# A change to a kernel

A Trainium2 kernel in raw Bass. Each change is traced through the code before it is run; then its result is given, and at the end why.

## The inputs

From the reference program:

~~~python
D_MODEL = 1024
BATCH = 1
SEQ = 256
DEPTH = 1
N_MEM = 256
EPS = 1e-6
S5_WIDTH = D_MODEL // 2
S5_GROUP = 16
S5_GROUPS = S5_WIDTH // S5_GROUP
S5_STATE = 64
DT_MIN = 1e-3
DT_MAX = 1e-1
M_WIDTH = D_MODEL // 2
M_HEADS = 4
M_HEAD_DIM = M_WIDTH // M_HEADS
M_CONV = 4
M_CHUNK = 128
X_HEADS = 4
X_HEAD_DIM = D_MODEL // X_HEADS
D_FF = ((8 * D_MODEL // 3 + 255) // 256) * 256
FFN_CONV = 3
IN_WIDTHS = (S5_WIDTH, M_WIDTH, M_WIDTH, M_WIDTH, M_WIDTH, M_HEADS, M_HEADS, 2 * D_MODEL)
IN_WIDTH = sum(IN_WIDTHS)
DEPTH_2 = 2
Q_BLOCK = 128
LN_EPS = 1e-5
RMS_EPS = 1e-5
N_BUCKETS = 32
MAX_DISTANCE = 2048
N_BIAS_COLS = 16
A_HEADS = 4
A_QK = 64
A_V = 128
B_PAIRS = ((128, 1), (512, 4), (2048, 16))
B_HEADS = 4
B_DIM = 64
C_HEADS = 8
C_KV_GROUPS = 2
C_DIM = 64
CMP_LEN = 32
CMP_STRIDE = 16
CMP_HIDDEN = 256
SLC_BLOCK = 64
SLC_TOP_N = 16
SLC_Q_CHUNK = 32
WIN_SIZE = 512
D_HEADS = 8
D_Q_LORA = 384
D_KV_LORA = 256
D_NOPE = 64
D_ROPE = 32
D_V = 64
ROPE_THETA = 10000.0
CONV_W = 3
def setup_inputs(seed=0):
    out = dict(first_inputs(seed))
    for name, value in second_inputs(seed + 1).items():
        if name != "x":
            out[name + "_2"] = value
    return out
def setup_inputs(seed=0):
    import zlib
    import numpy as np
    out = dict(_drawn_inputs(seed))
    spreads = {}
    factors = {'s5_lam_re': 64.0,
     's5_lam_im': 41.72,
     's5_b_re': 60.504,
     's5_b_im': 59.528,
     's5_c_re': 58.384,
     's5_c_im': 59.496,
     's5_log_dt': 43.184,
     's5_b_glu': 8.0,
     'm_conv_b': 8.0,
     'm_b_i': 8.0,
     'm_norm_g': 4.997,
     'b_gate': 8.0,
     'x_norm_g': 8.0,
     'mem_norm_g': 8.0,
     'f_norm_g': 3.629,
     'f_conv_b': 7.372,
     'ev_lambda_2': 3.395,
     'ev_subln_2': 8.0,
     'od_cmp_pe_2': 8.0,
     'od_q_norm_2': 8.0,
     'od_kv_norm_2': 8.0,
     'ffn_conv_b_2': 8.0}
    for name, (base, spread) in spreads.items():
        noise = np.random.default_rng([zlib.crc32(name.encode()), seed]).standard_normal(out[name].shape)
        drawn = base * np.exp(spread * noise) if base else spread * noise
        out[name] = jnp.asarray(drawn.astype(out[name].dtype))
    for name, factor in factors.items():
        out[name] = (out[name] * factor).astype(out[name].dtype)
    return out
~~~

## The kernel

This version passes the check below. Parts that the changes do not touch are left out, as marked.

~~~python
# ... lines 1 to 3 stand in the diff
from concourse import mybir
F32 = mybir.dt.float32
F32R = mybir.dt.float32r
BF16 = mybir.dt.bfloat16
I32 = mybir.dt.int32
ACT = mybir.ActivationFunctionType
ALU = mybir.AluOpType
AX = mybir.AxisListType
P = 128
SEQ, D, NT, KD = 256, 1024, 2, 8
H4, DH = 4, 128
S5N = 16
FF = 2816
FT = FF // P
FI = FT // 2
RING = 6
RAW = 3
SLOT = 2048
NEG = -1.0e30
RMS_EPS_1, RMS_EPS_2, LN_EPS = 1e-6, 1e-5, 1e-5
ALPHA = 4.0 ** 0.25
LAM_INIT = 0.8 - 0.6 * math.exp(0.0)
NCMP = 15
NCLS = 21
WAY_OUT = (0, 1, 3, 2)
REV = 383
TAIL = (4, 5, 6, 7)
C_ID, C_FLIP, C_TRI, C_ONE, C_MASK, C_HALF, C_ROPE, C_END = 0, 128, 256, 384, 512, 640, 642, 706
VECS = [
    [("mix_norm_g", 8), ("x_norm_g", 8), ("mem_norm_g", 8), ("f_norm_g", 8), ("m_conv_w", 32), ("m_conv_b", 8),
     ("s5_b_glu", 4), ("s5_d", 4), ("m_norm_g", 4), ("b_gate", 16), ("ev_subln_2", 1), ("od_q_norm_2", 3),
     ("od_kv_norm_2", 2)],
    [("s5_lam_re", 16), ("s5_lam_im", 16), ("od_cmp_pe_2", 32), ("f_conv_b", 44)],
# ... lines 37 to 58 left out
def shaped(a, dims):
# ... lines 60 to 62 left out
    return a.rearrange(f"p ({' '.join(names)}) -> p {' '.join(names)}", **dict(zip(names[1:], dims[1:])))
class Kernel:
    def __init__(self, nc, ins, out):
        self.nc, self.I, self.out = nc, ins, out
        self.T, self.A, self.V, self.G, self.S = nc.tensor, nc.scalar, nc.vector, nc.gpsimd, nc.sync
# ... lines 68 to 108 left out
        for name, at, dims in (("w0", 18480, [2, SLOT]), ("w1", 4096, [2, SLOT]), ("w2", 27752, [2, SLOT]), ("w3", 8192, [2, SLOT]), ("yS", 29800, [2, 4, SEQ]),
                               ("yG", 13312, [2, 4, SEQ]), ("yM", 10240, [2, 4, SEQ]), ("M", 0, [2, KD, SEQ])):
# ... lines 111 to 118 left out
        self.ps = self.ctx.enter_context(nc.psum_tensor("ps", [P, 8, 512], F32))
# ... lines 120 to 132 left out
    def cols(self, name, n):
        for b, vs in enumerate(VECS):
# ... lines 135 to 153 left out
    def take(self, *banks):
        for b in banks:
            if self.bank_free[b] is not None:
                self.T.wait_ge(*self.bank_free[b])
                self.bank_free[b] = None
    def filled(self, mm, b, also=(), by=None):
# ... lines 160 to 178 left out
    def act_rms(self, src, dst, scratch, ss, second=None):
        A = self.A
        self.a1(A.activation(scratch, src[:, 0, :], ACT.Square, accum_out=ss[:, 0:1]))
        if second is not None:
# ... lines 183 to 185 left out
        if dst is not None:
            A.wait_ge(*self.s_rstd.next("A"))
            self.done(A, A.activation(dst[:, 0, :], src[:, 0, :], ACT.Copy, scale=ss[:, 0:1]), self.s_xa)
# ... lines 189 to 210 left out
    def pe_transposes(self, src, kt=KD, banks=TAIL):
        T, out = self.T, []
        for k0 in range(0, kt, 2):
            b = self.next_bank(banks)
            self.take(b)
            for kk in range(min(2, kt - k0)):
# ... lines 217 to 221 left out
    def act_drain_gain(self, fills, dst, gain, kt=KD):
        A = self.A
        for i, k0 in enumerate(range(0, kt, 2)):
# ... lines 225 to 227 left out
            n = min(2, kt - k0)
            for kk in range(n):
                src = self.ps[:, fills[i][0], kk * SEQ:(kk + 1) * SEQ]
                ins = A.activation(dst[:, k0 + kk, :], src, ACT.Copy, scale=self.col(gain, k0 + kk))
# ... lines 232 to 235 left out
    def dve_drain_gain(self, fills, dst, gain, kt=KD):
        V = self.V
        for i, k0 in enumerate(range(0, kt, 2)):
# ... lines 239 to 241 left out
            n = min(2, kt - k0)
# ... lines 243 to 249 left out
    def dve_drain_plain(self, fills, dst, kt=KD):
        V = self.V
        for i, k0 in enumerate(range(0, kt, 2)):
# ... lines 253 to 257 left out
    def block1_memory(self):
# ... lines 259 to 264 left out
        self.qk, self.dg, self.E, self.ST = p(8192, 8, SEQ), p(10240, 8, P), p(11264, 8, P), p(12288, 8, P)
# ... lines 266 to 284 left out
    def early_units(self):
        I = self.I
# ... lines 287 to 306 left out
        self.place1 = dict(zip(self.split1, (0, 1, 2, 0, 1, 2, 0, 1, 3)))
        self.before1 = {29: 26, 30: 26, 31: 28, 32: 29, 33: 30, 34: 31, 35: 31}
    def sync_loads(self):
        S, I = self.S, self.I
        S.dma_start(self.X[:, 0, :], I["x"][0, 0:P]).then_inc(*self.s_x0.inc(16))
        S.dma_start(self.X[:, 1, :], I["x"][0, P:2 * P]).then_inc(*self.s_x1.inc(16))
        S.dma_start(self.cst[:, :], I["cst"]).then_inc(*self.s_cst.inc(16))
# ... lines 314 to 329 left out
        for b, vs in enumerate(VECS):
            r = 0
            for name, k in vs:
                src = flat[name] if name in flat else chunk(I[name][0])
                eng = S if n % 2 else self.A
# ... lines 335 to 337 left out
        S.dma_start(self.ld2[0:S5N, :], I["s5_log_dt"][0].rearrange("(n g) -> n g", g=2)).then_inc(*self.s_vec.inc(16))
        self.sync_ring(0)
        S.wait_ge(*self.s_vec.last())
    def sync_block1(self):
        S, I = self.S, self.I
        for u in range(1, 7):
            self.sync_ring(u)
        S.dma_start(self.MEM, I["mem"][0].rearrange("(t p) d -> p t d", p=P)).then_inc(*self.s_mem.inc(16))
# ... lines 346 to 348 left out
        _, _, _, _, k, per, _ = self.eu[u]
        return shaped(self.ring[:, u % RING, 0:k * per], (k, per))
    def sync_ring(self, u):
        kind, w, c0, _, k, per, n = self.eu[u]
        s = u % RING
        if u - RING in self.split1:
            self.S.wait_ge(*self.split1_done(u - RING))
        elif u >= RING:
            self.S.wait_ge(*self.full(self.eu_fills[u - RING][-1]))
        src = w.rearrange("(k p) n -> p k n", p=P)[:, :, c0:c0 + per]
        self.S.dma_start(self.ring_view(u), src).then_inc(*self.s_ring[s].inc(16))
    def pe_unit(self, u, ready=None):
        T = self.T
        kind, _, _, xT, k, per, n = self.eu[u]
# ... lines 363 to 371 left out
        for hh in range(halves):
            b = self.next_bank()
            self.take(b)
            for j in range(2):
                o = self.ps[:, b, j * n:(j + 1) * n]
                for kk in range(k):
                    if ready is not None and j == 0 and kk % 2 == 0:
                        T.wait_ge(*ready[kk // 2])
                    for q, (w, x) in enumerate(pairs):
# ... lines 381 to 410 left out
    def unit_bank(self, u, hh=0):
# ... lines 412 to 414 left out
    def pe_block1(self):
        T, ps = self.T, self.ps
# ... lines 417 to 422 left out
        for b, r in enumerate(VROWS):
# ... lines 424 to 456 left out
        self.ym_fills = self.pe_transposes(self.h8.rearrange("p (c h) d -> p c (h d)", c=2), kt=4)
# ... lines 458 to 486 left out
    def pe_out1(self):
        T, self.out_fills = self.T, {}
        for t in range(NT):
            for j, u in enumerate((33, 34, 35)):
# ... lines 491 to 495 left out
                for kk in range(KD):
                    if t == 1 and j == 2 and kk == KD // 2:
                        self.pe_turned(0)
                    for q, (w, x) in enumerate(((0, 0), (1, 0), (0, 1))):
# ... lines 500 to 507 left out
        T, ps = self.T, self.ps
# ... lines 509 to 517 left out
        T, ps = self.T, self.ps
# ... lines 519 to 524 left out
    def pe_s5_in(self, c4):
        self.take(0, 1, 2, 3)
        for i in range(2):
            for m in range(4):
                mm = self.T.matmul(self.ps[:, m, i * 256:i * 256 + 256], self.BT[i][32 * m:32 * m + 32, c4, :],
                                   self.uT[32 * m:32 * m + 32, c4, :], start=True, stop=True, tile_position=(32 * m, 0))
        self.bu_fills.append(self.filled(mm, 3, also=(0, 1, 2)))
    def pe_s5_out(self, c4):
        T = self.T
# ... lines 534 to 536 left out
        for i in range(2):
            for m in range(4):
                mm = T.matmul(self.ps[32 * m:32 * m + 32, b, 0:256], self.Cs[i][:, 4 * c4 + m, :], self.W5[5 + i][:, m, :],
                              start=i == 0, stop=i == 1, tile_position=(0, 32 * m))
        self.s5y_fills.append(self.filled(mm, b))
    def pe_mlstm_sums(self):
        T, ps = self.T, self.ps
# ... lines 544 to 550 left out
        T, ps = self.T, self.ps
# ... lines 552 to 556 left out
    def pe_mlstm_scores(self):
        T, ps, m = self.T, self.ps, self.mls
        self.qT, self.kT = self.qk[:, 0:4, :], self.qk[:, 4:8, :]
# ... lines 560 to 573 left out
        T, ps = self.T, self.ps
# ... lines 575 to 587 left out
        T, ps = self.T, self.ps
# ... lines 589 to 607 left out
    def act_block1(self):
        A = self.A
        ps = self.ps
# ... lines 611 to 647 left out
        self.act_drain_gain(self.ym_fills, self.yM, "m_norm_g", kt=4)
# ... lines 649 to 669 left out
        for hh in range(2):
# ... lines 671 to 674 left out
            self.a1(A.activation(sg[:, m, :], bank[:, 0, :], ACT.Sigmoid, bias=self.col("s5_b_glu", m)))
            self.drain(A, A.activation(sg[:, m + 1, :], bank[:, 1, :], ACT.Sigmoid, bias=self.col("s5_b_glu", m + 1)), f)
        for hh in range(2):
# ... lines 678 to 691 left out
    def act_fill_unit(self, u):
        A = self.A
        f = self.eu_fills[u][0]
        bank = self.unit_bank(u)
# ... lines 696 to 703 left out
        elif u < 19:
            m = 2 * (u - 11)
            A.wait_ge(*self.full(f))
            self.a1(A.activation(self.gates[:, m, :], bank[:, 0, :], ACT.Sigmoid, bias=self.col("b_gate", m)))
            self.drain(A, A.activation(self.gates[:, m + 1, :], bank[:, 1, :], ACT.Sigmoid, bias=self.col("b_gate", m + 1)), f)
# ... lines 709 to 713 left out
    def act_mlstm_decay(self):
# ... lines 715 to 717 left out
        self.a1(A.activation(self.lse, self.lse, ACT.Exp, scale=-1.0))
        self.done(A, A.activation(self.lse, self.lse, ACT.Ln, bias=1.0), m["lse"])
    def act_mlstm_exp(self):
# ... lines 721 to 725 left out
        self.a1(A.activation(self.em, self.em, ACT.Exp, scale=-1.0))
        self.done(A, A.activation(self.wst, self.wst, ACT.Exp), m["wexp"])
    def act_silu(self, i):
        A, m = self.A, self.mls
        A.wait_ge(*m["conv"].next("A"))
        self.done(A, A.activation(self.qk[:, i, :], self.qk[:, i, :], ACT.Silu), m["silu"])
# ... lines 732 to 735 left out
    def dve_block1(self):
        V, ps = self.V, self.ps
# ... lines 738 to 741 left out
        for b, r in enumerate(VROWS):
# ... lines 743 to 773 left out
        self.dve_drain_gain(self.ym_fills, self.yM, "m_norm_g", kt=4)
# ... lines 775 to 784 left out
        for hh in range(2):
# ... lines 786 to 788 left out
        for hh in range(2):
# ... lines 790 to 871 left out
    def dve_s5_c_halves(self):
        v = self.V
        v.wait_ge(*self.s_s5in.at(8 * 16))
        half = bc(bc(self.cst[:, C_HALF:C_HALF + 2], 2, [P, 2, 64]), 1, [P, 4, 2, 64])
        self.v1(v.tensor_tensor(self.Cn[0], self.Cn[0], half, ALU.mult))
        self.done(v, v.tensor_tensor(self.Cn[1], self.Cn[1], half, ALU.mult), self.s5sem["cn"])
# ... lines 878 to 883 left out
        v, v1, ps = self.V, self.v1, self.ps
# ... lines 885 to 895 left out
    def dve_s5_scan(self, c4):
# ... lines 897 to 899 left out
        br, bi = (self.ps[:, 0:4, i * 256:i * 256 + 256] for i in range(2))
# ... lines 901 to 905 left out
        v1(v.tensor_tensor(zr, br, Tr, ALU.mult))
# ... lines 907 to 909 left out
        self.drain(v, v.tensor_tensor(t1, br, Ti, ALU.mult), f)
# ... lines 911 to 939 left out
        v, v1, m, ps = self.V, self.v1, self.mls, self.ps
# ... lines 941 to 947 left out
    def dve_gates_max(self):
        v, v1, m, ps = self.V, self.v1, self.mls, self.ps
# ... lines 950 to 952 left out
        amax, rm, mp, E = self.amax, self.rm, self.mp, self.E
# ... lines 954 to 957 left out
        v1(v.memset(mp[:, 0:4], 0.0))
        v1(v.tensor_tensor(mp[:, 4:8], amax, self.gtot[:, 0:4], ALU.add))
        v1(v.tensor_tensor(rm, rm, mp, ALU.max))
        self.done(v, v.tensor_tensor(E, E, bc(rm, 2, [P, 8, P]), ALU.subtract), m["e"])
        v1(v.tensor_tensor(self.iw, mp, rm, ALU.subtract))
        v1(v.tensor_tensor(self.em, self.bcum, rm, ALU.add))
        self.done(v, v.tensor_tensor(self.wst, self.a8[:, 0:4], amax, ALU.subtract), m["wst"])
    def dve_conv_qk(self, i):
        v, v1, qk, qkp = self.V, self.v1, self.qk, self.qkp
# ... lines 967 to 969 left out
        v1(v.tensor_scalar(qk[:, i, :], qkp[:, i, 0:SEQ], self.col("m_conv_w", i), self.col("m_conv_b", i), ALU.mult, ALU.add))
        for j in range(1, 4):
            ins = v.scalar_tensor_tensor(qk[:, i, :], qkp[:, i, j:j + SEQ], self.col("m_conv_w", 8 * j + i), qk[:, i, :],
# ... lines 973 to 978 left out
        v, v1, m, ps = self.V, self.v1, self.mls, self.ps
# ... lines 980 to 988 left out
    def dve_mlstm_values(self):
        v, v1, m, ps = self.V, self.v1, self.mls, self.ps
        pair = lambda b: ps[:, b, 0:264].rearrange("p (h d) -> p h d", h=2)[:, :, 0:129]
        v.wait_ge(*self.full(self.c_fill))
        v1(v.tensor_copy(self.C[:, 0:2, 0:129], pair(2)))
        self.drain(v, v.tensor_copy(self.C[:, 2:4, 0:129], pair(3)), self.c_fill)
        N, T = self.N, self.Tn
        for g in range(4):
            v.wait_ge(*self.full(self.n_fills[g]))
            self.drain(v, v.tensor_copy(N[:, 2 * g:2 * g + 2, 0:129], pair(g)), self.n_fills[g])
        for g in range(2):
            f = self.i_fills[g]
            v.wait_ge(*self.full(f))
            self.drain(v, v.tensor_tensor(T[:, 2 * g:2 * g + 2, 0:129], pair(f[0]), bc(self.iw[:, 4 + 2 * g:6 + 2 * g], 2, [P, 2, 129]), ALU.mult), f)
# ... lines 1003 to 1016 left out
    def pool_block1(self):
        G, I = self.G, self.I
        for b in self.Bf:
            self.g1(G.memset(b, 0.0))
        for i, name in enumerate(("s5_b_re", "s5_b_im")):
# ... lines 1022 to 1024 left out
        for i, name in enumerate(("s5_c_re", "s5_c_im")):
# ... lines 1026 to 1058 left out
    def block1(self):
# ... lines 1060 to 1073 left out
        self.amax, self.rm, self.mp = self.sm(4), self.sm(8), self.sm(8)
# ... lines 1075 to 1089 left out
        for at in (4096, 8192, 12288, 16384):
# ... lines 1091 to 1096 left out
    def late_units(self):
        I = self.I
        self.lu = lu = []
        def unit(w, c0, k=KD, per=256, split=True):
            lu.append(((k, per), lambda v: [(v, w.rearrange("(k p) n -> p k n", p=P)[:, :, c0:c0 + per])], 1, split))
            return len(lu) - 1
        def ffn(w_up, w_down, first, then=()):
            up, down = w_up.rearrange("(k p) n -> p k n", p=P), w_down.rearrange("(k p) n -> p k n", p=P)
            at, then = {}, list(then)
            def add(n, i):
                if n == "d":
                    lu.append(((2, D), lambda v: [(v, down[:, 2 * i:2 * i + 2, :])], 1, True))
                else:
                    c0 = 256 * (i + FI * (first if n == "a" else 1 - first))
                    lu.append(((KD, 256), lambda v: [(v, up[:, :, c0:c0 + 256])], 1, True))
# ... lines 1112 to 1131 left out
        at = {}
# ... lines 1133 to 1156 left out
        def keys(i):
            lu.append(((KD, 256), lambda v, c0=768 + 128 * i: [
                (v[:, :, 128 * b:128 * b + 128], wk[:, :, c0 + 256 * b:c0 + 128 + 256 * b]) for b in range(2)], 2, True))
            self.u_k.append(len(lu) - 1)
        def compress(i):
            kv, half = divmod(i, 2)
            w1 = I["od_cmp_w1_2"][0, kv].rearrange("(j p) n -> p j n", p=P)
            lu.append(((8, 256), lambda v: [(v, w1[:, 8 * half:8 * half + 8, :])], 1, False))
# ... lines 1165 to 1170 left out
        keys(0)
        compress(1)
        keys(1)
# ... lines 1174 to 1178 left out
        at = {c: unit(I["od_w_out_2"][0], c * 256) for c in WAY_OUT[1:]}
# ... lines 1180 to 1193 left out
        self.turn = {u: i for i, u in enumerate(turns)}
        self.aside, self.before = {}, {}
# ... lines 1196 to 1202 left out
        sums, n_split, kept = [0] * RAW, 0, []
        for u, (_, _, n, split) in enumerate(lu):
# ... lines 1205 to 1228 left out
    def sync_unit(self, u):
        S = self.S
        if u >= RAW:
            if self.lu[u - RAW][3]:
                S.wait_ge(*self.s_lo.at(2 * self.split_no[u - RAW] + 2))
            else:
                S.wait_ge(*self.unit_done(u - RAW))
        for dst, src in self.lu[u][1](self.raw_view(u)):
            S.dma_start(dst, src).then_inc(*self.s_raw[u % RAW].inc(16))
    def act_split(self, u):
# ... lines 1239 to 1243 left out
        if self.before.get(u) is not None:
# ... lines 1245 to 1267 left out
    def pe_ready(self, ready, tiles, kk):
        for t in tiles:
            i = 2 * t + kk // 4
            if ready[i] is not None:
                self.T.wait_ge(*ready[i])
                ready[i] = None
    def pe_late(self, u, kind, xT, ready=None, between=None, bank=None):
        T = self.T
# ... lines 1276 to 1287 left out
        for hh in range(halves):
            b = self.next_bank() if bank is None else bank
            self.take(b)
            for j in range(2):
                o = self.ps[:, b, j * 256:(j + 1) * 256]
                if j and between is not None:
                    between()
                for kk in range(k):
                    if ready is not None:
                        self.pe_ready(ready, range(NT) if kind == "F" else (j,), kk)
                    for q, (w, x) in enumerate(pairs):
# ... lines 1299 to 1314 left out
        bank = self.bank2(fill)
# ... lines 1316 to 1319 left out
        T = self.T
# ... lines 1321 to 1358 left out
    def act_parts(self, fills, free, gain=None):
        A = self.A
        if free is not None:
            A.wait_ge(*free)
        for i, f in enumerate(fills):
            hi = self.hTr[:, 0, 2 * i:2 * i + 2, :]
            A.wait_ge(*self.full(f))
            if gain is None:
                self.done(A, A.copy(hi, self.bank2(f)), self.s_hhi)
            else:
                bank = self.bank2(f)
                self.a1(A.activation(hi[:, 0, :], bank[:, 0, :], ACT.Copy, scale=self.col(gain, 2 * i)))
                self.done(A, A.activation(hi[:, 1, :], bank[:, 1, :], ACT.Copy, scale=self.col(gain, 2 * i + 1)), self.s_hhi)
    def dve_parts(self, fills, gain=None):
        V = self.V
        for i, f in enumerate(fills):
# ... lines 1375 to 1377 left out
            if gain is None:
# ... lines 1379 to 1387 left out
    def dve_stats(self, c, xs, tiles=range(NT)):
# ... lines 1389 to 1415 left out
    def pe_ffn(self, then=None):
        T = self.T
# ... lines 1418 to 1434 left out
        self.pe_down_last(then is None)
        return hf
    def pe_first(self, units, n, turn_at=4):
        T, fills = self.T, []
        xh, xl = self.hparts
        for t in range(NT):
            for j, u in enumerate(units):
# ... lines 1442 to 1445 left out
                for kk in range(KD):
# ... lines 1447 to 1449 left out
                    for q, (w, x) in enumerate(((wh, xh), (wl, xh), (wh, xl))):
# ... lines 1451 to 1461 left out
        T = self.T
# ... lines 1463 to 1470 left out
    def pe_up(self, n, i, half=None):
        T, u = self.T, self.ff[n, i]
# ... lines 1473 to 1476 left out
        for m in range(2) if half is None else (half,):
            for kk in range(KD):
                for q, (w, x) in enumerate(((wh, xh), (wh, xl), (wl, xh))):
                    mm = T.matmul(self.ps[:, b, m * 256:m * 256 + 256], w[:, kk, m * P:(m + 1) * P], x[:, kk, :],
                                  start=kk == 0 and q == 0, stop=kk == KD - 1 and q == 2)
        if half != 0:
            self.ff_fills[n, i] = self.filled(mm, b, by=self.s_unit)
    def pe_down(self, i):
        T = self.T
# ... lines 1486 to 1491 left out
    def pe_down_bank(self, i, tt, hf, stop=False):
        wh, wl = (shaped(a, (2, D)) for a in self.parts_of(self.ff["d", i]))
        gh, gl = self.gTr[:, i % 2, 0], self.gTr[:, i % 2, 1]
        for m in range(2):
            for q, (g, w) in enumerate(((gh, wh), (gh, wl), (gl, wh))):
# ... lines 1497 to 1500 left out
        T, i = self.T, FI - 1
# ... lines 1502 to 1517 left out
    def act_ffn(self, cols, out):
        self.act_freed(out[WAY_OUT[1]])
        self.act_freed(out[WAY_OUT[3]])
        for j, f in enumerate(self.up_fills):
# ... lines 1522 to 1537 left out
    def act_conv(self, n, i, cols):
# ... lines 1539 to 1542 left out
        bank = self.bank2(f)
        for m in range(2):
            ins = A.activation(y[:, m, :], bank[:, m, :], ACT.Identity, bias=cols("b", n, 2 * i + m), scale=cols(2, n, 2 * i + m))
# ... lines 1546 to 1581 left out
        bank = self.bank2(f)
# ... lines 1583 to 1592 left out
        if self.ff_kind == 1:
            self.dve_conv("b", i, cols)
    def dve_gate(self, i):
        V, p = self.V, i % 2
        y, g, fb = self.y[p], self.g32[p], self.ff_fills["b", i]
        V.wait_ge(*self.s_gelu.next("V"))
        if self.ff_kind == 1:
            self.done(V, V.tensor_tensor(g, y[0], y[1], ALU.mult), self.s_prod)
        else:
            V.wait_ge(*self.full(fb))
            ins = V.tensor_tensor(g, y[0], self.bank2(fb), ALU.mult)
            self.drain(V, ins, fb)
        V.wait_ge(*self.s_ghi.next("V"))
        self.done(V, V.tensor_tensor(self.gTr[:, p, 1], g, self.gTr[:, p, 0].bitcast(F32), ALU.subtract), self.s_g)
    def new_attention(self, groups):
        self.att = groups
        self.sc = [self.place(self.att_at + i * 1024, 1024) for i in range(2)]
        self.pt = [self.place(self.att_at + 2048 + i * 1024, 1024) for i in range(2)]
        self.nm, self.dn = ([self.sm(8) for _ in range(4)] for _ in range(2))
    def scores(self, i):
        return self.ps[:, 2 * (i % 2):2 * (i % 2) + 2, :].rearrange("p a n -> p (a n)")
    def pe_attention(self, quarters, start=0):
        n = len(self.att)
        for i in range(start, n + 1):
            if i < n:
                self.pe_turn(i)
            if i + 2 < n:
                self.pe_scores(i + 2)
            if i > start:
                self.pe_values(i - 1)
            for q, b in quarters.get(i, ()):
                self.pe_y(q, b)
    def pe_scores(self, i):
# ... lines 1626 to 1634 stand in the diff
        self.T.wait_ge(*self.drained(g["s"]))
        g["t"] = []
        for b0 in range(0, len(bl), 4):
            bank = 4 + b0 // 4
            self.take(bank)
            for j, (c0, w) in enumerate(bl[b0:b0 + 4]):
                mm = self.T.transpose(self.ps[0:w, bank, j * P:(j + 1) * P], self.sc[i % 2][:, c0:c0 + w], self.ident)
            g["t"].append(self.filled(mm, bank))
    def pe_values(self, i):
        g, p = self.att[i], i % 2
        kw = g["blocks"][0][1]
        self.take(6 + p)
        self.pe_wait_drained(g["t"])
        for c0, n, terms in g["pv"]:
            for kk, (b, r) in enumerate(terms):
                mm = self.T.matmul(self.ps[:, 6 + p, c0:c0 + n], self.pt[p][0:kw, b * P:(b + 1) * P], r,
                                   start=kk == 0, stop=kk == len(terms) - 1)
        g["o"] = self.filled(mm, 6 + p)
    def act_attention(self, quarters, start=0, also={}):
        n = len(self.att)
        for i in range(start, n + 1):
            if i < n:
                self.act_turned(i)
            if i + 1 < n:
                self.act_exp(i + 1)
            if i in also:
                also[i]()
            for q in quarters.get(i, ()):
                self.act_y(q)
    def act_turned(self, i):
        self.turned(self.A, self.A.copy, i, 0)
    def dve_turned(self, i):
# ... lines 1667 to 1676 left out
    def act_exp(self, i):
# ... lines 1678 to 1681 left out
        if g["whole"]:
            c0, w = g["segs"][0]
            all_ = slice(c0, c0 + w * len(g["segs"]))
            self.drain(A, A.activation(self.sc[p][:, all_], self.sc[p][:, all_], ACT.Exp), g["s"])
            return
        src, scale = (self.scores(i), g["scale"]) if g["bias"] is None else (self.sc[p], 1.0)
        for j, (c0, w) in enumerate(g["segs"]):
            ins = A.activation(self.sc[p][:, c0:c0 + w], src[:, c0:c0 + w], ACT.Exp, bias=self.nm[b][:, j:j + 1], scale=scale,
# ... lines 1690 to 1709 left out
    def by_segment(self, g, a):
        c0, w = g["segs"][0]
        ns = len(g["segs"])
        return a[:, c0:c0 + w * ns].rearrange("p (s w) -> p s w", s=ns)
    def dve_max(self, i):
        V, g, p = self.V, self.att[i], i % 2
        V.wait_ge(*self.full(g["s"]))
        if i >= 2:
            V.wait_ge(*self.full(self.att[i - 2]["t"][-1]))
        src = self.scores(i)
        if g["bias"] is not None:
            for o, s, b in g["bias"](src, self.sc[p]):
                self.v1(V.scalar_tensor_tensor(o, s, g["scale"], b, ALU.mult, ALU.add))
            src = self.sc[p]
        ns = len(g["segs"])
        nm = self.nm[i % 4][:, 0:ns]
        ins = V.tensor_reduce(nm, self.by_segment(g, src), AX.X, ALU.max, negate=True)
        if g["clamp"]:
            self.v1(ins)
            ins = V.tensor_scalar(nm, nm, -NEG * 0.1, None, ALU.min)
        if g["bias"] is None:
            self.v1(ins)
            ins = V.tensor_scalar(nm, nm, g["scale"], None, ALU.mult)
        if g["whole"]:
            self.v1(ins)
            rows = self.by_segment(g, src)
            ins = V.tensor_tensor(rows, rows, bc(nm, 2, list(rows.shape)), ALU.add)
        self.done(V, ins, self.s_max)
    def dve_sum(self, i):
        V, g = self.V, self.att[i]
        V.wait_ge(*self.drained(g["s"]))
        self.v1(V.tensor_reduce(self.dn[i % 4][:, 0:len(g["segs"])], self.by_segment(g, self.sc[i % 2]), AX.X, ALU.add))
    def dve_out(self, i):
        V, g, p = self.V, self.att[i], i % 2
        d = self.dn[i % 4][:, 0:len(g["segs"])]
        V.wait_ge(*self.drained(g["s"]))
        if g["clamp"]:
            self.v1(V.tensor_scalar(d, d, 1.0, None, ALU.max))
        self.v1(V.reciprocal(d, d))
        V.wait_ge(*self.full(g["o"]))
# ... lines 1750 to 1767 stand in the diff
        base = self.bt_at
        self.BTl = self.place(base, NCLS, 256)
        self.oh, self.tb, self.brow = self.place(base, 4, 384), self.place(base + 1536, 32), self.place(base + 1600, 4, 384)
    def dve_bias_table(self):
        self.v1(self.V.memset(self.tb[:, 0:NCLS], 0.0))
        self.done(self.V, self.V.memset(self.tb[32:33, 0:NCLS], NEG), self.s_tb)
    def sync_bias_table(self):
        S, rb = self.S, self.I["rel_bias_2"]
        S.wait_ge(*self.s_tb.at(1))
        S.dma_start(self.oh[0:33, :, :], self.I["oh"]).then_inc(*self.s_oh.inc(16))
        S.dma_start(self.tb[0:32, 0:8], rb[:, 0:8]).then_inc(*self.s_oh.inc(16))
        S.dma_start(self.tb[0:32, 9:21], rb[:, 4:16]).then_inc(*self.s_oh.inc(16))
    def pe_bias_rows(self):
        self.T.wait_ge(*self.s_oh.at(48))
        self.brow_fills = []
        for c, (c0, w) in enumerate(self.CLS):
            self.take(c)
            mm = self.T.matmul(self.ps[0:w, c, 0:384], self.tb[0:33, c0:c0 + w], self.oh[0:33, c, :], start=True, stop=True)
            self.brow_fills.append(self.filled(mm, c))
    def dve_bias_rows(self):
        for c, (c0, w) in enumerate(self.CLS):
            f = self.brow_fills[c]
            self.V.wait_ge(*self.full(f))
            self.drain(self.V, self.V.tensor_copy(self.brow[0:w, c, :], self.ps[0:w, c, 0:384][:, ::-1]), f)
    def sync_bias_rows(self):
        for c, (c0, w) in enumerate(self.CLS):
            self.S.wait_ge(*self.drained(self.brow_fills[c]))
            self.S.dma_start(self.I["scratch"][c0:c0 + w, :], self.brow[0:w, c, :]).then_inc(*self.s_brow.inc(16))
    def pool_bias_rows(self):
        scr = self.I["scratch"]
        self.G.wait_ge(*self.s_brow.at(64))
        for h in range(NCLS):
# ... lines 1800 to 1803 left out
    def pe_way_out(self, units, last):
        T, order = self.T, [units[c] for c in WAY_OUT]
        xh, xl = self.hparts
        self.out_fills = {}
        for t, j in ((None, 0), *((t, j) for t in range(NT) for j in (1, 2, 3))):
# ... lines 1809 to 1813 left out
            for tt in range(NT) if t is None else (t,):
                o = self.ps[:, b, 256 * tt:256 * tt + 256] if t is None else self.ps[:, b, 0:256]
                for kk in range(k):
                    if t is None and tt == 0 and kk == 4:
# ... lines 1818 to 1821 left out
                    for q, (w, x) in enumerate(((wh, xh), (wl, xh), (wh, xl))):
# ... lines 1823 to 1826 left out
    def dve_add_tile(self, c, f, t, alpha=None):
# ... lines 1828 to 1830 left out
        if alpha is None:
# ... lines 1832 to 1835 left out
    def dve_add_half(self, b, alpha=None):
# ... lines 1837 to 1839 left out
        if alpha is None:
# ... lines 1841 to 1867 left out
    def dve_add_chunk(self, c, f, alpha=None):
        V, xs = self.V, self.X[:, :, c * 256:(c + 1) * 256]
        V.wait_ge(*self.full(f))
        if alpha is None:
# ... lines 1872 to 1875 left out
    def cross_attention(self):
# ... lines 1877 to 1887 left out
        T = self.T
# ... lines 1889 to 1908 left out
        S = self.S
        S.wait_ge(*self.split1_done(32))
# ... lines 1911 to 2016 left out
        self.dve_rms_quarters(1, sq2, ss_f, self.X, self.rowsb[:, 0, :], self.s_final)
        self.dve_quarter(ef, 2)
        self.dve_quarter(ef, 3)
        G = self.G
        G.wait_ge(*self.s5sem["merged"].at(4))
        G.dma_start(xrow, self.I["x_norm_g"][0].partition_broadcast(P)).then_inc(*self.s_xrow.inc(16))
        self.pool_bias_rows()
        G.dma_start(self.place(20480, 4, 64), self.I["ev_lambda_2"][0].partition_broadcast(P)).then_inc(*self.s_lp.inc(16))
        self.G.wait_ge(*self.full(self.att[-1]["s"]))
        self.pool_rows(1, self.I["f_norm_g"][0])
        self.pool_rows(0, self.I["final_norm_g"])
    def cross_group(self, t, hp, qT, y):
        def out(ps, ri, f):
            o = y[:, t, hp * 512:hp * 512 + 512].rearrange("p (h d) -> p h d", h=2)
            self.drain(self.V, self.V.tensor_tensor(o, ps.rearrange("p (h d) -> p h d", h=2), bc(ri, 2, [P, 2, 256]), ALU.mult), f)
        h0 = 2 * hp
        return self.group(
            1 / 16, None,
            [(j * 256, 256, [qT[:, 2 * (h0 + j) + k, t * P:(t + 1) * P] for k in range(2)],
              [self.kX[:, 2 * (h0 + j) + k, :] for k in range(2)]) for j in range(2)],
            [(0, 256), (256, 256)], [(b * P, P) for b in range(4)],
            [(j * 256, 256, [(2 * j + kt, self.vX[:, kt, (h0 + j) * 256:(h0 + j + 1) * 256]) for kt in range(2)]) for j in range(2)], out)
    def even_layer(self):
        p = self.place
        qa, ka, va = p(4096, 8, SEQ), p(6144, 4, SEQ), p(7168, NT, 512)
        B = [[p(8192 + i * 2048, 4, SEQ), p(9216 + i * 2048, 2, SEQ), p(9728 + i * 2048, 2, SEQ)] for i in range(3)]
        y, sq = p(14336, NT, 768), p(17408, P)
        self.ev_tmp, lp = p(18944, 512).rearrange("p (h d) -> p h d", h=4), p(20480, 4, 64)
        self.lam, l2, ss = self.sm(1), self.sm(2), self.sm(8)
        self.lr = [self.sm(4) for _ in range(2)]
        groups = []
        for t in range(NT):
            for mp in range(2):
                groups.append(self.causal(
                    t, [mp * 4 + h for h in range(4)], lambda m: [qa[:, m, :]], lambda m: [ka[:, m // 2, :]],
                    (0, 4, self.BTl[:, 0:4, :]), 0.125, lambda m, kt: va[:, kt, (m % 4) * P:(m % 4 + 1) * P], P,
                    self.diff_out(t, mp, y)))
        for t in range(NT):
            step = 2 if t == 0 else 1
            for h0 in range(0, 4, step):
                groups.append(self.dilated_group(t, list(range(h0, h0 + step)), B, y))
        self.new_attention(groups)
        self.new_stats(4)
        self.new_y(y, [lambda: self.s_subln.at(1), lambda: self.drained(self.att[5]["o"]),
                       lambda: self.s_subln.at(2), lambda: self.drained(self.att[9]["o"])], 6)
        head = lambda tt, h: y[:, tt, h * P:(h + 1) * P]
        apart = lambda a: a.rearrange("p (m g) t -> p g m t", g=2)
        T = self.T
        first = self.ev_order[0:3]
        pf = dict(zip(first, self.ev_fills))
        banks = {6: 6, 7: 7, 9: 5, 10: 7, 11: 7, 12: 6, 13: 4, 14: 5}
        for c in self.ev_order[3:]:
            between = None
            if c == 14:
                def between():
                    self.pe_wait_drained([pf[12], pf[13]])
                    self.pe_scores(4)
            pf[c] = self.pe_late(self.u_ev[c], "T" if c in (11, 14) else "F", self.hparts, between=between, bank=banks.get(c))[0]
            if c == 6:
                self.pe_wait_drained([pf[1], pf[3]])
                self.pe_scores(0)
            if c == 7:
                self.pe_scores(1)
            if c == 9:
                self.pe_turn(0)
                self.pe_scores(2)
            if c == 10:
                self.pe_turn(1)
                self.pe_scores(3)
                self.pe_values(0)
            if c in (11, 12):
                self.pe_turn(c - 9)
                self.pe_values(c - 10)
# ... lines 2090 to 2097 left out
        for c in self.ev_order:
# ... lines 2099 to 2103 left out
            elif c >= 6 and (c - 6) % 3:
                self.act_evac(pf[c], B[(c - 6) // 3][(c - 6) % 3])
# ... lines 2106 to 2131 left out
        for c in self.ev_order:
# ... lines 2133 to 2147 left out
            elif c >= 6 and (c - 6) % 3 == 0:
                self.dve_evac_halves(pf[c], apart(B[(c - 6) // 3][0]))
# ... lines 2150 to 2178 left out
                if h < 3:
                    self.v1(ins)
                else:
                    self.done(V, ins, self.s_subln)
        normed(0)
        self.dve_attention({8: [0], 9: [2, 1]}, 4, {4: lambda: normed(1), 6: lambda: self.dve_split(self.u_evo[WAY_OUT[1]])})
        G = self.G
        G.wait_ge(*self.s_final.at(4))
        G.wait_ge(*self.unit_done(self.u_ev[first[1]]))
        for a in [qa, B[0][0], B[1][0]]:
            self.g1(G.memset(a, 0.0))
        self.done(G, G.memset(B[2][0], 0.0), self.s_zero)
        self.pool_rows(0, self.I["ev_subln_2"][0], n=P)
        G.wait_ge(*self.s_subln.at(2))
        self.layer_tail(0, self.u_evo, [self.u_evo[WAY_OUT[2]]])
    def diff_out(self, t, mp, y):
        def out(ps, ri, f):
            V = self.V
            yv, pv = y[:, t, 0:512].rearrange("p (h d) -> p h d", h=4), ps.rearrange("p (h d) -> p h d", h=4)
            if mp == 0:
                self.drain(V, V.tensor_tensor(yv, pv, bc(ri, 2, [P, 4, P]), ALU.mult), f)
                return
            self.v1(V.tensor_scalar(self.lr[t], ri, self.lam[:, 0:1], None, ALU.mult))
            self.drain(V, V.tensor_tensor(self.ev_tmp, pv, bc(self.lr[t], 2, [P, 4, P]), ALU.mult), f)
            self.done(V, V.tensor_tensor(yv, yv, self.ev_tmp, ALU.subtract), self.s_diff)
        return out
    def dilated_group(self, t, hh, B, y):
        keys, nk, n = (t + 1) * P, t + 1, len(hh)
        def bias(S, sc):
            f = lambda a: a[:, 0:3 * n * keys].rearrange("p (h k) -> p h k", h=3 * n)
            return [(f(sc), f(S), self.BTl[:, 9 + 3 * hh[0]:9 + 3 * hh[0] + 3 * n, 0:keys][:, :, ::-1])]
        def out(ps, ri, f):
            o = y[:, t, 512 + 64 * hh[0]:512 + 64 * (hh[0] + n)].rearrange("p (h d) -> p h d", h=n)
            self.drain(self.V, self.V.tensor_tensor(o, ps[:, 0:64 * n].rearrange("p (h d) -> p h d", h=n), bc(ri, 2, [P, n, 64]), ALU.mult), f)
        return self.group(
            0.125, bias,
            [((3 * j + i) * keys, keys, [B[i][0][:, h, t * P:(t + 1) * P]], [B[i][1][:, h // 2, 0:keys]])
             for j, h in enumerate(hh) for i in range(3)],
            [(3 * keys * j, 3 * keys) for j in range(n)], [(b * P, P) for b in range(3 * nk * n)],
            [(64 * j, 64, [((3 * j + i) * nk + kt, B[i][2][:, kt, h * 64:h * 64 + 64]) for i in range(3) for kt in range(nk)])
             for j, h in enumerate(hh)], out)
    def layer_tail(self, l, units, after):
        rows = (self.I["ln_g_2"], self.I["ln_b_2"])
        hf = self.next_norm(self.X, self.s_ln, 8 * l)
        self.pe_way_out(units, (3, 3 if l == 0 else 1))
        out = self.out_fills
        self.new_ffn(1 + l, 0)
        if l == 0:
            self.od_hf = self.pe_ffn((self.X, self.s_ln, 4))
            self.od_fills = self.pe_first(self.u_od, (256, 256, 184), 0)
        else:
            self.pe_ffn()
        def cols(tap, n, m):
            return self.col("ffn_conv_b_2", m + l * FT) if tap == "b" else self.col(f"ffn_conv_w_2{l}", m + tap * FT)
        for i in range(2):
            self.pool_rows(i, rows[i][l, 0])
        mv = self.mv
        self.act_y(3)
        for u in after:
            self.act_split(u)
        self.act_ask(ACT.Sqrt)
        self.act_freed(units[WAY_OUT[0]])
        for t in range(NT):
            self.act_root(mv[:, t, 1:2])
            self.act_quarter(hf, 2 * t)
            self.act_quarter(hf, 2 * t + 1)
        self.act_ffn(cols, units)
        self.dve_y(3)
        for u in after:
            self.dve_split(u)
        self.dve_add_chunk(WAY_OUT[0], out[None, 0], ALPHA)
        self.dve_freed(units[WAY_OUT[0]])
        for j in (1, 2, 3):
            self.dve_add_tile(WAY_OUT[j], out[0, j], 0, ALPHA)
# ... lines 2253 to 2264 left out
        for i in range(2):
            self.pool_rows(i, rows[i][l, 1])
# ... lines 2267 to 2285 left out
    def odd_layer(self):
        at = [4096]
# ... lines 2288 to 2292 left out
        qT, kT, vv = take(2, 4, SEQ), take(2, SEQ), take(NT, 2, P)
# ... lines 2294 to 2308 left out
        self.new_attention(self.odd_groups(qT, kT, vv, kc, vc, qfT, kfT, vm, y))
# ... lines 2310 to 2312 left out
        T = self.T
# ... lines 2314 to 2316 left out
        cqf = self.pe_transposes(cqn, kt=3)
        self.pe_wait_normed()
        ckf = self.pe_transposes(ckn, kt=2)
# ... lines 2320 to 2365 left out
        self.act_drain_gain(cqf, cqT, "od_q_norm_2", kt=3)
# ... lines 2367 to 2372 left out
        for hh in range(2):
# ... lines 2374 to 2387 left out
        self.dve_drain_gain(cqf, cqT, "od_q_norm_2", kt=3)
        self.dve_drain_gain(ckf, ckT, "od_kv_norm_2", kt=2)
        self.dve_split(self.u_q[1])
        self.dve_evac_halves(qf_[0], qT[:, :, 0:2, :])
        for hh in range(2):
# ... lines 2393 to 2400 left out
        self.dve_evac(vf_, vv)
        self.dve_max(0)
        self.dve_split(self.u_odo[0])
        for hh in range(2):
# ... lines 2405 to 2430 left out
    def pe_compress(self, kv, half, XS):
        T, u, b = self.T, self.u_cmp[2 * kv + half], 2 * kv
        if half == 0:
# ... lines 2434 to 2437 left out
        for j in range(8):
            mm = T.matmul(self.ps[0:30, b, 0:256], XS[:, kv, 8 * half + j, :, :].rearrange("p g c -> p (g c)"), sv[:, j, :],
                          start=half == 0 and j == 0, stop=half == 1 and j == 7)
        if half == 0:
# ... lines 2442 to 2449 left out
        T, b = self.T, 3
# ... lines 2451 to 2459 left out
    def dve_blocks(self, kv, f, KS, XS):
        V, bank = self.V, self.bank2(f)
# ... lines 2462 to 2465 left out
        for g in range(2):
            for half in range(2):
                sv = KS[:, 2 * kv + g, 16 * half:16 * half + 16 * NCMP].rearrange("p (c j e) -> p j c e", c=NCMP, e=2)[:, :, :, 0]
                self.done(V, V.tensor_tensor(XS[:, kv, 8 * half:8 * half + 8, g, :], sv, bc(pe[:, 8 * half:8 * half + 8], 2, [P, 8, NCMP]),
                                             ALU.add), self.s_xs)
    def dve_rotate(self, tt, uq, qf, kf):
        V, v1, rt, kr, Gt = self.V, self.v1, self.rt, self.kr, self.Gt
        q4 = uq.rearrange("p t (h c) -> p t h c", h=8)
        cs = self.cst[:, C_ROPE + 32 * tt:C_ROPE + 32 * tt + 16]
        sn = self.cst[:, C_ROPE + 32 * tt + 16:C_ROPE + 32 * tt + 32]
        v1(V.tensor_copy(qf[:, tt, :, 0:64], q4[:, tt, :, 0:64]))
        x1, x2 = q4[:, tt, :, 64:80], q4[:, tt, :, 80:96]
        csb, snb = bc(cs, 1, [P, 8, 16]), bc(sn, 1, [P, 8, 16])
        v1(V.tensor_tensor(rt[0], x1, csb, ALU.mult))
        v1(V.tensor_tensor(rt[1], x2, snb, ALU.mult))
        v1(V.tensor_tensor(qf[:, tt, :, 64:80], rt[0], rt[1], ALU.subtract))
        v1(V.tensor_tensor(rt[0], x1, snb, ALU.mult))
        v1(V.tensor_tensor(rt[1], x2, csb, ALU.mult))
        v1(V.tensor_tensor(qf[:, tt, :, 80:96], rt[0], rt[1], ALU.add))
        y1, y2 = Gt[:, tt, 664:680], Gt[:, tt, 680:696]
        ra, rb = rt[0][:, 0, :], rt[1][:, 0, :]
        v1(V.tensor_tensor(ra, y1, cs, ALU.mult))
        v1(V.tensor_tensor(rb, y2, sn, ALU.mult))
        v1(V.tensor_tensor(kr[:, 0:16], ra, rb, ALU.subtract))
        v1(V.tensor_tensor(ra, y1, sn, ALU.mult))
        v1(V.tensor_tensor(rb, y2, cs, ALU.mult))
        v1(V.tensor_tensor(kr[:, 16:32], ra, rb, ALU.add))
        self.done(V, V.tensor_copy(kf[:, tt, :, 64:96], bc(kr, 1, [P, 8, 32])), self.s_rot)
    def odd_groups(self, qT, kT, vv, kc, vc, qfT, kfT, vm, y):
        groups = []
        qh = lambda h: qT[:, h // 4, h % 4, :]
        for t in range(NT):
            nh = 8 if t == 0 else 4
            for br in (1, 0, 2) if t == 0 else (0, 1, 2):
                if br == 0:
                    groups.append(self.compressed_group(t, qh, kc, vc, y))
                    continue
                for h0 in range(0, 8, nh):
# ... lines 2504 to 2510 stand in the diff
                    (0, nh, self.BTl[:, 8:9, :]), 96 ** -0.5, lambda h, kt: vm[:, kt, 64 * h:64 * h + 64], 64,
                    self.mla_out(t, h0, nh, y)))
        return groups
    def compressed_group(self, t, qh, kc, vc, y):
        n = NCMP if t else 7
        def bias(S, sc):
            f = lambda a: a[:, 0:8 * n].rearrange("p (h c) -> p h c", h=8)
            return [(f(sc), f(S), self.BTl[:, 0:8, 0:16 * (n - 1) + 1:16][:, :, ::-1])]
        return self.group(
            0.125, bias,
            [(n * h, n, [qh(h)[:, t * P:(t + 1) * P]], [kc[:, NCMP * (h // 4):NCMP * (h // 4) + n]]) for h in range(8)],
            [(n * h, n) for h in range(8)], [(n * h, n) for h in range(8)],
            [(64 * h, 64, [(h, vc[0:n, h // 4, :])]) for h in range(8)], self.nsa_out(t, 0, 0, 8, y), clamp=True, whole=True)
    def nsa_out(self, t, br, h0, nh, y):
        def out(ps, ri, f):
            V, gr = self.V, self.gr[:, 0:nh]
            yv = y[:, t, 64 * h0:64 * (h0 + nh)].rearrange("p (h d) -> p h d", h=nh)
            pv = ps[:, 0:64 * nh].rearrange("p (h d) -> p h d", h=nh)
            V.wait_ge(*self.s_gates.at(1))
            self.v1(V.tensor_tensor(gr, ri, self.Gt[:, t, 8 * br + h0:8 * br + h0 + nh], ALU.mult))
            gb = bc(gr, 2, [P, nh, 64])
            if br == (t == 0):
                self.drain(V, V.tensor_tensor(yv, pv, gb, ALU.mult), f)
                return
            self.drain(V, V.tensor_tensor(self.tmp8[:, 0:nh, :], pv, gb, ALU.mult), f)
            ins = V.tensor_tensor(yv, yv, self.tmp8[:, 0:nh, :], ALU.add)
            if br == 2:
                self.done(V, ins, self.s_nsa)
            else:
                self.v1(ins)
        return out
    def mla_out(self, t, h0, nh, y):
        def out(ps, ri, f):
            o = y[:, t, 512 + 64 * h0:512 + 64 * (h0 + nh)].rearrange("p (h d) -> p h d", h=nh)
            pv = ps[:, 0:64 * nh].rearrange("p (h d) -> p h d", h=nh)
            self.drain(self.V, self.V.tensor_tensor(o, pv, bc(ri, 2, [P, nh, 64]), ALU.mult), f)
# ... lines 2547 to 2553 left out
    def store(self):
        S, X = self.S, self.X
        for i in range(4):
            t, c = i // 2, slice(512 * (i % 2), 512 * (i % 2) + 512)
            S.wait_ge(*self.s_ln.at(12 + i + 1))
            S.dma_start(self.out[0, t * P:(t + 1) * P, c], X[:, t, c]).then_inc(*self.s_out.inc(16))
        S.wait_ge(*self.s_out.last())
# ... lines 2561 to 2577 left out
def shape_constants():
    import numpy as np
# ... lines 2580 to 2593 left out
    for m in range(REV):
# ... lines 2595 to 2597 left out
        for k, keep in enumerate((d >= 0, 0 <= d <= 128, d >= 0 and d % 4 == 0, d >= 0 and d % 16 == 0)):
            oh[bucket if keep else 32, k, m] = 1.0
    return c, oh
def kernel(**inputs):
    import numpy as _np
    import concourse.bacc as _bacc
    from concourse import mybir as _mybir
    from concourse.bass_utils import run_bass_kernel_spmd as _run
# ... lines 2606 to 2617 left out
~~~

## The check

Each version is built for the chip and then run in the instruction-level simulator with its race detector on. The run must end, and the outputs must be finite and agree with the reference within bounds. A version can fail by a data race, a semaphore race, a deadlock, NaN or inf, wrong values, a read of memory that it has not written, or a refusal by the build. The simulator fills memory that was never written with NaN and refuses most reads of bytes that still belong to an earlier tile.

## Change 1, to the kernel above

~~~diff
--- before.py
+++ after.py
@@ -1,3 +1,4 @@
+import itertools
 import math
 from contextlib import ExitStack
 import concourse.bass as bass
@@ -1626,9 +1627,10 @@
         g, p = self.att[i], i % 2
         self.take(2 * p, 2 * p + 1)
         S = self.scores(i)
-        for c0, w, lhsTs, rhss in g["qk"]:
+        for c0, w, lhsTs, rhss, *rows in g["qk"]:
             for kk, (l, r) in enumerate(zip(lhsTs, rhss)):
-                mm = self.T.matmul(S[:, c0:c0 + w], l, r, start=kk == 0, stop=kk == len(lhsTs) - 1)
+                half = dict(tile_position=(rows[0], 0)) if rows else {}
+                mm = self.T.matmul(S[:, c0:c0 + w], l, r, start=kk == 0, stop=kk == len(lhsTs) - 1, **half)
         g["s"] = self.filled(mm, 2 * p + 1, also=(2 * p,))
     def pe_turn(self, i):
         g, bl = self.att[i], self.att[i]["blocks"]
@@ -1750,18 +1752,21 @@
         g["out"](self.ps[:, 6 + p, :], d, g["o"])
     def group(self, scale, bias, qk, segs, blocks, pv, out, clamp=False, whole=False):
         return dict(scale=scale, bias=bias, qk=qk, segs=segs, blocks=blocks, pv=pv, out=out, clamp=clamp, whole=whole)
-    def causal(self, t, heads, q, k, bt, scale, vrhs, dv, out):
+    def causal(self, t, heads, q, k, bt, scale, vrhs, dv, out, rows=None):
         keys, nk, nh = (t + 1) * P, t + 1, len(heads)
+        half = (lambda a, h: a) if rows is None else (lambda a, h: a[rows(h):rows(h) + 64])
+        qk = [(j * keys, keys, [half(a, h)[:, t * P:(t + 1) * P] for a in q(h)], [half(a, h)[:, 0:keys] for a in k(h)],
+               *([] if rows is None else [rows(h)])) for j, h in enumerate(heads)]
+        if rows is not None:
+            two = [[x for x in qk if x[4] == r] for r in (0, 64)]
+            qk = [x for pair in itertools.zip_longest(*two) for x in pair if x is not None]
         def bias(S, sc):
             j0, m, b = bt
             s0, n = j0 * keys, m * keys
             f = lambda a: a[:, s0:s0 + n].rearrange("p (h k) -> p h k", h=m)
             bv = b[:, :, 0:keys][:, :, ::-1]
             return [(f(sc), f(S), bv if b.shape[1] == m else bv.broadcast_to([P, m, keys]))]
-        return self.group(scale, bias,
-                          [(j * keys, keys, [a[:, t * P:(t + 1) * P] for a in q(h)], [a[:, 0:keys] for a in k(h)])
-                           for j, h in enumerate(heads)],
-                          [(j * keys, keys) for j in range(nh)], [(j * P, P) for j in range(nh * nk)],
+        return self.group(scale, bias, qk, [(j * keys, keys) for j in range(nh)], [(j * P, P) for j in range(nh * nk)],
                           [(j * dv, dv, [(j * nk + kt, vrhs(h, kt)) for kt in range(nk)]) for j, h in enumerate(heads)], out)
     CLS = ((0, 9), (9, 4), (13, 4), (17, 4))
     def bias_memory(self):
@@ -2504,7 +2509,8 @@
                     groups.append(self.causal(
                         t, list(range(h0, h0 + nh)), lambda h: [qh(h)], lambda h, br=br: [kT[:, br - 1, :]],
                         (0, nh, self.BTl[:, h0:h0 + nh, :]), 0.125,
-                        lambda h, kt, br=br: vv[:, kt, br - 1, 64 * (h // 4):64 * (h // 4) + 64], 64, self.nsa_out(t, br, h0, nh, y)))
+                        lambda h, kt, br=br: vv[:, kt, br - 1, 64 * (h // 4):64 * (h // 4) + 64], 64, self.nsa_out(t, br, h0, nh, y),
+                        (lambda h: 64 * (h // 4)) if nh == 8 else None))
             for h0 in range(0, 8, nh):
                 groups.append(self.causal(
                     t, list(range(h0, h0 + nh)), lambda h: [qfT[:, h, :]], lambda h: [kfT[:, h, :]],
~~~

### Trace

1. The hunks, in order.
 - `import itertools` is added and touches no buffer.
 - `pe_scores` accepts an optional fifth tuple item and passes `tile_position=(rows[0], 0)` to matmuls writing banks 2p and 2p+1.
 - `causal` gains `rows=None`. When it is set, both operands are cut to 64 partitions, the row is appended, and the entries are interleaved by row.
 - The list literal in the `self.group(...)` call becomes `qk`; segments, blocks and pv are unchanged.
 - `odd_groups` passes `lambda h: 64 * (h // 4)` when nh == 8. These are the t = 0 groups of br 1 and br 2. They read `qT` and `kT`.

2. Tuple shapes at the shared consumer. `for c0, w, lhsTs, rhss, *rows in g["qk"]` gives `rows == []` for the four-item tuples of `cross_group`, `dilated_group`, `compressed_group`, and `causal` without rows. Then `half` is `{}` and the call is the old one. With rows, the item is an int, so rows[0] is 0 or 64. The MLA and even-layer calls give no last argument. Does any other printed line unpack `g["qk"]`? None does.

3. The list for t = 0, br = 1. Here keys = 128 and nh = 8. Before interleaving, head j has c0 = 128j. The rows are 0 for j = 0..3 and 64 for j = 4..7. `two` holds four and four entries. `zip_longest` gives heads 0, 4, 1, 5, 2, 6, 3, 7, with no padding. All eight survive, and each keeps its own c0, so scores still land at column 128h. Segments, bias `f`, blocks and pv are indexed by j, so the issue order does not disturb them. At t = 1, nh is 4 and rows is None, so those groups keep the old list.

4. Do two different row tiles write one PSUM bank together? The Trainium skill's PSUM page says that such writes from different row tiles into one bank × quadrant collide. `scores(i)` flattens two banks of 512 columns. Heads 0..3 write columns 0..511, bank 2p, all from row tile 0. Heads 4..7 write 512..1023, bank 2p+1, all from row tile 64. First trip: head 0 to bank 2p, head 4 to bank 2p+1. Middle: head 2 and head 6, again 2p and 2p+1. Last: head 3 columns 384..511 in 2p, and head 7 columns 896..1023 in 2p+1. The bank boundary is exactly the row-tile boundary. The interleaving puts neighbours in different banks, and neither bank gets both row tiles, so this collision closes.

5. Previous and next users of these banks. `self.take(2 * p, 2 * p + 1)` waits for the recorded drain of both before head 0. For p = 0, the next group with the same parity also goes through `take`. In `pe_attention`, `pe_turn` writes banks 4 and 5, and `pe_values` writes 6 + p; other matmuls into banks 0 and 1 come behind `take` as well. So no full-array matmul shares a bank with an unfinished half-array one.

6. Accumulation flags. Each entry has one lhsT and one rhs, so kk is only 0 and start and stop are both true. A start clears written-bits over the bank, so head 1's start clears head 0's bits. Head 0 has no later accumulating matmul, and its data remains. Interleaving therefore opens no two multi-step groups in one bank.

7. Completion signal. `g["s"] = self.filled(mm, 2 * p + 1, also=(2 * p,))` is attached to the last matmul, now head 7 at row tile 64, while head 3 at row tile 0 comes just before it. Could head 7 signal while head 3 is still writing bank 2p? The skill's TensorE page states that MATMULs complete in program order across tiles, and that a single increment on the last is sound. So bank 2p is complete as well. `dve_max` keeps its wait on this fill, and `act_exp` its wait on `s_max`, which `dve_max` raises. The count per group is still one increment, so no semaphore value shifts.

8. Operand legality. `a[rows(h):rows(h) + 64]` slices a two-dimensional AP of 128 partitions to 0..63 or 64..127, then free columns 0..127 are taken. lhsT is [64, 128], rhs is [64, 128], and the output is [128, 128] from partition 0. Row position 64 matches the SBUF start partition of both operands, and column position 0 matches the output start, which is what the skill requires. `pe_s5_in` already passes `tile_position=(32 * m, 0)` with a partition-sliced pair, 128 output columns and one bank per row tile. Its tiles are 32 rows high, while these are 64; the skill's advanced page allows 64-row tiling. The output of 128 columns fits a bank.

9. Is the discarded half really without contribution? Earlier, head h multiplied all 128 rows of `kT[:, br - 1, :]`, which is one tile for both KV groups. Since the same k tile serves heads 0 and 4, q must be zero in the wrong group's rows. Which half holds group g? `self.dve_evac_halves(qf_[0], qT[:, :, 0:2, :])` gives a destination of [P, g, m, SEQ]. The even layer passes `apart`, whose axes are also p g m t with head 2m + g, beside keys chunk `h // 2`. In a natural head chunk, g = 0 is the lower 64 rows and g = 1 the upper 64. In the odd layer the g axis is `h // 4`, so head 0 has rows 0..63 and head 4 has rows 64..127.

10. The helper body and the zero-fill of `qT` are left out, so the half assignment rests on that parallel. A check from the other side: `vv` selects 64 * (h // 4) for the same group, and natural-order K channels place group g in rows 64g. Both agree with the new lambda. Dropping products with zero q leaves the score sums the same apart from accumulation detail, so value drift is negligible.

11. Readiness of bytes. The new reads are subsets of the old reads of `qT` and `kT`, and `pe_scores` still issues the whole group in one call, with the same preceding waits. No read of head 4 moves ahead of a wait, since none lies inside the loop. Later writers of those buffers waited on the group's fill or something after it, and that fill is still the last matmul.

12. Late binding. The new lambda depends only on h and is consumed when `causal` builds the list. `half` is called there too. `itertools` is imported at the module top, and `half` in `pe_scores` is a local dict distinct from the function in `causal`.

13. Weighing. The riskiest new access is the concurrent pair at row tiles 0 and 64. It is closed by c0 = 128h over 512-column banks with rows 64 * (h // 4), together with `take` before and the last-matmul signal after. The remaining doubt is the unseen half layout and the builder's acceptance of a 64-row tile for this dtype; the printed lines give no fault in either. The forecast is that the version passes.

Verdict before the run: it passes the check (chance of passing: 91 in 100).

### Result

The version passed the check. It also gave the right result on a Trainium2 chip.

## Why change 1 passed

A near version failed with a data race:

~~~text
PsumBankConflict: PSUM bank conflict (core 0): PE WRITE(ps) and the earlier PE WRITE(ps) both use PSUM bank 0, partitions 0-31, and nothing orders them: the earlier instruction is PE instruction #3283 and engine PE is only synchronized with PE instructions through #3234. PSUM collision: two Tensor Engine matmuls from different row tiles (stationary operands at SBUF partitions 0 and 64, tiling mode 64x128) write the same PSUM bank quadrant (partitions 0-127 and 0-127) without ordering. The PE array runs different row tiles of one tiling mode concurrently; on trn2 this is NRT error 1004 (PSUM_COLLISION) at 4 or more fp32 columns per matmul and silently wrong sums at 1-2 columns.
[cut]
~~~

From that version to this one:

~~~diff
--- before.py
+++ after.py
@@ -2056,5 +2056,5 @@
                     t, [mp * 4 + h for h in range(4)], lambda m: [qa[:, m, :]], lambda m: [ka[:, m // 2, :]],
                     (0, 4, self.BTl[:, 0:4, :]), 0.125, lambda m, kt: va[:, kt, (m % 4) * P:(m % 4 + 1) * P], P,
-                    self.diff_out(t, mp, y), lambda m: 64 * (m % 2)))
+                    self.diff_out(t, mp, y)))
         for t in range(NT):
             step = 2 if t == 0 else 1
@@ -2218,6 +2218,6 @@
         return self.group(
             0.125, bias,
-            [((3 * j + i) * keys, keys, [B[i][0][r:r + 64, h, t * P:(t + 1) * P]], [B[i][1][r:r + 64, h // 2, 0:keys]], r)
-             for i in range(3) for j, h in enumerate(hh) for r in [64 * (h % 2)]],
+            [((3 * j + i) * keys, keys, [B[i][0][:, h, t * P:(t + 1) * P]], [B[i][1][:, h // 2, 0:keys]])
+             for j, h in enumerate(hh) for i in range(3)],
             [(3 * keys * j, 3 * keys) for j in range(n)], [(b * P, P) for b in range(3 * nk * n)],
             [(64 * j, 64, [((3 * j + i) * nk + kt, B[i][2][:, kt, h * 64:h * 64 + 64]) for i in range(3) for kt in range(nk)])
@@ -2511,5 +2511,5 @@
                         (0, nh, self.BTl[:, h0:h0 + nh, :]), 0.125,
                         lambda h, kt, br=br: vv[:, kt, br - 1, 64 * (h // 4):64 * (h // 4) + 64], 64, self.nsa_out(t, br, h0, nh, y),
-                        lambda h: 64 * (h // 4)))
+                        (lambda h: 64 * (h // 4)) if nh == 8 else None))
             for h0 in range(0, 8, nh):
                 groups.append(self.causal(
~~~

The easiest place to break is a PSUM bank shared by row tiles 0 and 64. The PSUM skill page and the message both state that two TensorE writes from different row tiles may not overlap in one bank and quadrant.

In the passing version only the t = 0, `nh == 8` groups of br 1 and br 2 are split; the MLA groups pass no `rows`. Head j starts at column 128j, so heads 0 to 3 (rows 0) fill columns 0 to 511, bank 2p. Heads 4 to 7 (rows 64) fill 512 to 1023, bank 2p + 1. `64 * (h // 4)` thus switches row tile exactly at the bank boundary, and the `zip_longest` neighbours use different banks.

The near version also split the even layer by `64 * (m % 2)`. At t = 0 its four heads, alternating rows 0 and 64, all lie in columns 0 to 511. At t = 1 heads 0 and 1 share bank 0. Its dilated groups at t = 0 put head j = 1 at column 384, in the bank of head j = 0. The message gives bank 0 and SBUF partitions 0 and 64. It does not name the group; the first even group is likely. Restoring full 128-row operands there removes the differing row tiles. `take` guards earlier users of a bank, but orders nothing inside a group.

The trace in hindsight. Step 4 decided it, with the bank and row-tile count that the near run confirms.

Step 8 is wrong where it gives `pe_s5_in` "128 output columns": `i * 256:i * 256 + 256` is 256 free columns on 128 partitions. The new output, 128 free columns, still fits a bank.

Steps 9 and 10 inferred the half layout from a parallel in the even layer, and the zeros in `qT` from the k tile that heads 0 and 4 share, as the filling lines are left out. Step 11 spoke of later writers that are also left out. The passed check and the right chip result settle that the halves match and that the 64-row tile is accepted. The conclusions of the other steps stand.

To carry over. When matmuls are split over PE row tiles, list each one's PSUM bank beside its row start, and check that no bank quadrant receives two row tiles of one tiling mode without a wait or an explicit drain between them.
